# A change to a kernel

A Trainium2 kernel in raw Bass. Each change is traced through the code before it is run; then its result is given, and at the end why.

## The inputs

From the reference program:

~~~python
D_MODEL = 1024
BATCH = 1
SEQ = 1024
DEPTH = 1
MEM_LEN = 256
RWKV_HEAD_DIM = 64
RWKV_WIDTH = D_MODEL // 2
RWKV_HEADS = RWKV_WIDTH // RWKV_HEAD_DIM
DECAY_LORA = 64
ICLR_LORA = 64
GATE_LORA = 160
RWKV_IN = 3 * RWKV_WIDTH + DECAY_LORA + ICLR_LORA + GATE_LORA
RWKV_GN_EPS = 64e-5
DIFF_HEAD_DIM = 64
DIFF_WIDTH = D_MODEL - RWKV_WIDTH
DIFF_HEADS = DIFF_WIDTH // (2 * DIFF_HEAD_DIM)
DIFF_IN = 3 * DIFF_WIDTH
MIX_IN = RWKV_IN + DIFF_IN
Q_BLOCK = 128
CROSS_HEADS = 4
CROSS_HEAD_DIM = D_MODEL // CROSS_HEADS
N_EXPERTS = 32
TOP_K = 4
D_FF_EXPERT = D_MODEL
SWIGLU_LIMIT = 7.0
SWIGLU_ALPHA = 1.702
MOE_BLOCK = 128
NORM_EPS = 1e-5
kernel_name = 'hymba_rwkv7_diffattn_moe_layer'
_drawn_inputs = setup_inputs
def setup_inputs(seed: int = 0) -> dict:
    key = jax.random.key(seed)
    ks = iter(jax.random.split(key, 48))
    f32 = jnp.float32
    L, D, E, F = DEPTH, D_MODEL, N_EXPERTS, D_FF_EXPERT
    C, d = RWKV_WIDTH, DIFF_HEAD_DIM
    def normal(shape, scale):
        return scale * jax.random.normal(next(ks), shape, f32)
    def gain(shape):
        return 1.0 + 0.02 * jax.random.normal(next(ks), shape, f32)
    def uniform(shape, lo, hi):
        return jax.random.uniform(next(ks), shape, f32, lo, hi)
    return {
        'x': normal((BATCH, SEQ, D), 1.0),
        'mem': normal((BATCH, MEM_LEN, D), 1.0),
        'norm_mix_g': gain((L, D)),
        'w_in': normal((L, D, MIX_IN), D ** -0.5),
        'shift_mu': uniform((L, RWKV_IN), 0.0, 1.0),
        'w0': uniform((L, C), -4.0, 1.0),
        'w_decay_up': normal((L, DECAY_LORA, C), 0.5 * DECAY_LORA ** -0.5),
        'a0': normal((L, C), 0.1),
        'w_iclr_up': normal((L, ICLR_LORA, C), ICLR_LORA ** -0.5),
        'w_gate_up': normal((L, GATE_LORA, C), GATE_LORA ** -0.5),
        'k_k': 0.85 + normal((L, C), 0.02),
        'k_a': gain((L, C)),
        'r_k': normal((L, RWKV_HEADS, RWKV_HEAD_DIM), 0.1),
        'lnx_g': gain((L, C)),
        'lnx_b': normal((L, C), 0.01),
        'lambda_q1': normal((L, d), 0.1),
        'lambda_k1': normal((L, d), 0.1),
        'lambda_q2': normal((L, d), 0.1),
        'lambda_k2': normal((L, d), 0.1),
        'subln_g': gain((L, 2 * d)),
        'w_out': normal((L, D, D), D ** -0.5),
        'norm_cross_g': gain((L, D)),
        'norm_mem_g': gain((L, D)),
        'w_cq': normal((L, D, D), D ** -0.5),
        'w_ckv': normal((L, D, 2 * D), D ** -0.5),
        'w_co': normal((L, D, D), D ** -0.5),
        'norm_ffn_g': gain((L, D)),
        'w_router': normal((L, D, E), D ** -0.5),
        'b_router': normal((L, E), 0.01),
        'w1': normal((L, E, D, 2 * F), D ** -0.5),
        'b1': normal((L, E, 2 * F), 0.01),
        'w2': normal((L, E, F, D), F ** -0.5),
        'b2': normal((L, E, D), 0.01),
        'norm_final_g': gain((D,)),
    }
def setup_inputs(seed=0):
    import zlib
    import numpy as np
    out = dict(_drawn_inputs(seed))
    spreads = {}
    factors = {'k_k': 3.499,
     'lnx_b': 6.765,
     'norm_cross_g': 6.26,
     'norm_mem_g': 4.999,
     'b1': 44.927,
     'b2': 51.434,
     'norm_final_g': 8.076,
     'norm_ffn_g': 5.462,
     'b_router': 8.0}
    for name, (base, spread) in spreads.items():
        noise = np.random.default_rng([zlib.crc32(name.encode()), seed]).standard_normal(out[name].shape)
        drawn = base * np.exp(spread * noise) if base else spread * noise
        out[name] = __import__('jax').numpy.asarray(drawn.astype(out[name].dtype))
    for name, factor in factors.items():
        out[name] = (out[name] * factor).astype(out[name].dtype)
    return out
~~~

## The kernel

This version passes the check below. Parts that the changes do not touch are left out, as marked.

~~~python
from contextlib import ExitStack
import numpy as np
import concourse.bass as bass
from concourse import mybir
F32 = mybir.dt.float32
BF16 = mybir.dt.bfloat16
F32R = mybir.dt.float32r
I32 = mybir.dt.int32
U32 = mybir.dt.uint32
ALU = mybir.AluOpType
ACT = mybir.ActivationFunctionType
AX = mybir.AxisListType.X
P = 128
EPS = 1e-5
ds = bass.ds
class Steps:
    def __init__(self, sem, names, back=1):
        self.sem, self.names, self.start = sem, names, max(1, back * len(names))
        self.at = 0
    def round(self):
        self.at = 0
    def value(self, name, i=0):
        return i * len(self.names) + self.start + self.names.index(name) + 1
    def step(self, name):
        self.at %= len(self.names)
        assert self.names[self.at] == name, (self.names[self.at], name)
        self.at += 1
        return self.sem, 1
    def so_far(self, i=0):
        return i * len(self.names) + self.start + self.at
    def end(self, rounds=1):
        return rounds * len(self.names) + self.start
class Scope:
# ... lines 34 to 36 left out
    def sb(self, name, shape, dt=F32):
        return self.ctx.enter_context(self.nc.sbuf_tensor(f"{self.name}_{name}", shape, dt))
    def ps(self, name, shape, dt=F32):
        return self.ctx.enter_context(self.nc.psum_tensor(f"{self.name}_{name}", shape, dt))
    def sem(self, name):
        made = self.nc.alloc_semaphore(f"{self.name}_{name}")
        self.ctx.callback(Scope.spent.append, made)
        return made
# ... lines 45 to 55 left out
def make_constants(nc, S, C):
    C.ident = S.sb("ident", [P, P])
    made = S.steps("pool_made", ["zero", "ident"])
# ... lines 59 to 70 left out
def project_channels(nc, name, w, high, low, results, raw, w_in, factors=None, mu=None, also=()):
    T = 1024
    per = len(results)
    with ExitStack() as ctx:
        S = scope(nc, ctx, name)
# ... lines 76 to 163 left out
    at = 0
# ... lines 165 to 182 left out
def front(nc, I, u, pieces, high, low, kv_rows, places, C, next_w, next_raw, next_in):
    D, TT = 1024, 8
# ... lines 185 to 189 left out
    with ExitStack() as ctx:
        S = scope(nc, ctx, "front")
        gains = S.sb("gains", [P, D])
        mem_gains = S.sb("mem_gains", [P, D])
        rows = S.sb("rows", [P, 2, D])
# ... lines 195 to 198 left out
        sums, mean, root, rstd = (S.sb(n, [P, TT + 2]) for n in ("sums", "mean", "root", "rstd"))
        products = S.sb("lam_products", [P, 2, 64])
        lam_sums = S.sb("lam_sums", [P, 4])
        flipped = S.ps("flipped", [P, 2, D])
# ... lines 203 to 205 left out
        x_in = [S.sem(f"x_in{t}") for t in range(TT)]
# ... lines 207 to 209 left out
        pe_steps = S.steps("pe", ["mem0", "mem1"] + [n for m in range(8) for n in [f"kv{m}"] + [f"turn{t}" for t in turns_after.get(m, [])]] +
                           [f"value{t}" for t in range(TT)])
        act_steps = S.steps("act", ["mem_sum0", "mem_sum1", "mem_root", "mem0", "mem1"] + [f"sum{t}" for t in range(TT)] + ["root"] +
                            [n for m in range(8) for n in [f"kv{m}"] + ([f"split{m - 6}"] if m >= 6 else []) +
                             [f"high{t}" for t in turns_after.get(m, [])]] +
                            ["powers"] + [f"value{t}" for t in range(TT)])
        dve_steps = S.steps("dve", ["mem_mean", "mem_rstd", "mem_rows0", "mem_rows1", "mean", "rstd", "rows0", "rows1"] +
                            [n for t in range(TT) for n in ([f"split{t - 6}"] if t >= 6 else []) + [f"low{t}"] + ([f"rows{t + 2}"] if t + 2 < TT else [])] +
                            ["q_scale", "k_scale", "cross_scale", "product0", "product1", "sums", "difference", "lambda"])
# ... lines 219 to 222 left out
        with nc.Block() as block:
# ... lines 224 to 250 left out
            def _(pe):
                pe.sem_inc(pe_steps.sem, pe_steps.start)
                def turn(slot, name):
# ... lines 254 to 309 left out
                act.wait_ge(dve_steps.sem, dve_steps.value("mean"))
# ... lines 311 to 334 left out
                    dve.tensor_scalar(mean[:, part], sums[:, part], 1.0 / D, EPS, ALU.mult, ALU.add).then_inc(*dve_steps.step(prefix + "mean"))
# ... lines 336 to 376 left out
def diff_attention(nc, q, k, v, heads, oT, C, next_w, next_raw, next_in):
    H, T, B = 4, 1024, 8
    HIDDEN = -1.0e30
    units = [(b, h) for b in range(B) for h in range(H)]
    N = len(units)
    RING = 3
    with ExitStack() as ctx:
        S = scope(nc, ctx, "attn")
# ... lines 385 to 394 left out
        sums, mean, rstd = (stat[:, i * N:(i + 1) * N] for i in range(3))
        gain = S.sb("gain", [P, 1])
        scores = S.ps("scores", [P, 2, T])
        flipped = S.ps("flipped", [P, T])
# ... lines 399 to 478 left out
                dve.tensor_scalar(mean, sums, 1.0 / P, EPS, ALU.mult, ALU.add).then_inc(*normed.step("mean"))
# ... lines 480 to 526 left out
                act.wait_ge(normed.sem, normed.value("mean"))
# ... lines 528 to 585 left out
def rwkv_gates_keys(nc, I, low, u, sig, a, gate, kkn, fall, masks, C):
    T, HEADS, QUARTER = 1024, 8, 256
    with ExitStack() as ctx:
        S = scope(nc, ctx, "keys")
# ... lines 590 to 596 left out
        gather = S.sb("gather", [P, 16, 32])
        spread = S.sb("spread", [32, 16, P])
        root = S.sb("root", [32, QUARTER])
# ... lines 600 to 607 left out
        pe_steps = S.steps("pe", [n for c in range(4) for n in (f"pair{c}", f"sum{c}")] + [f"gate{n}" for n in range(4)] +
                           [f"wide{c}" for c in range(4)])
        act_steps = S.steps("act", ["xwa", "square0", "square1", "xg", "xg2", "sig0", "a0", "square2", "sig1", "a1", "square3", "sig2", "a2", "sig3", "a3",
                                    "root", "gate0", "gate1", "gate2", "gate3"])
        dve_steps = S.steps("dve", ["ones", "zeros", "other"] + [f"k{c}" for c in range(4)] +
                            [n for c in range(2) for n in (f"scan{c}", f"grow{c}")] + ["scan2", "scan3", "floor", "inverse", "grow2", "grow3"] +
                            [f"kkn{c}" for c in range(4)])
# ... lines 615 to 771 left out
                dve.wait_ge(act_steps.sem, act_steps.value("root"))
# ... lines 773 to 782 left out
def rwkv_chunks(nc, u, a, sig, kkn, fall, masks, outputs, gate, C):
    corr_mask, level_mask, blocks, own = masks
    NCH, H, CT = 8, 8, 4
    SIDE, GROUPS = 16, 8
# ... lines 787 to 789 left out
    with ExitStack() as ctx:
        S = scope(nc, ctx, "chunk")
# ... lines 792 to 816 left out
        rows = power[:, 1]
        mean, variance = S.sb("mean", [P, H]), S.sb("variance", [P, H])
# ... lines 819 to 825 left out
        pe_steps = S.steps("products", ["turn", "bonus"] + [f"corr{h}" for h in range(H)] + ["rhs"] + level_names +
                           ["solve", "state", "y"])
        act_steps = S.steps("act", ["v", "k", "b", "rhs"] +
                            [f"l{l}_p{g}" for l in LEVELS for g in groups] + ["solve", "y"])
        pool_steps = S.steps("pool", [f"part{l}" for l in LEVELS])
        dve_steps = S.steps("vector", ["r", "edge", "state_in"] + [f"mask{h}" for h in range(H)] + ["inv", "invT", "bonus"] +
                            [f"l{l}_{w}{g}" for l in LEVELS for g in groups for w in ("s", "t")
                             if not (l == LEVELS[-1] and w == "s")] +
                            ["add0", "add1", "scale0", "scale1"])
# ... lines 835 to 856 left out
        with nc.Block() as block:
# ... lines 858 to 919 left out
            def _(act):
# ... lines 921 to 934 left out
                def root(t):
# ... lines 936 to 938 left out
                    act.wait_ge(pe_out.sem, pe_out.value("turn", t))
# ... lines 940 to 943 left out
                    act.wait_ge(pe_steps.sem, pe_steps.value("turn", i))
# ... lines 945 to 1026 left out
                    dve.tensor_reduce(mean[:].rearrange("p (c g) -> p c g", c=CT), y, AX, ALU.add).then_inc(*dve_out.step("sum"))
                    follows(t)
                    dve.tensor_scalar(mean[:], mean[:], 1.0 / 64, None, ALU.mult).then_inc(*dve_out.step("mean"))
# ... lines 1030 to 1038 left out
                    dve.wait_ge(act_out.sem, act_out.value("root", t))
# ... lines 1040 to 1138 left out
                    pe.wait_ge(dve_out.sem, dve_out.value("rows", t))
# ... lines 1140 to 1239 left out
def project_and_norm(nc, name, lhs, w, x, gain, C, load, high, low, raw, next_w, next_raw, next_in):
    D, T, COLS, TT = 1024, 1024, 256, 8
    PARTS = D // COLS
    LAST = PARTS - 1
    with ExitStack() as ctx:
        S = scope(nc, ctx, name)
# ... lines 1246 to 1248 left out
        rows = S.sb("rows", [P, 2, D])
        junk = S.sb("junk", [P, D])
        sums, mean, root, rstd = (S.sb(n, [P, TT]) for n in ("sums", "mean", "root", "rstd"))
        product = S.ps("product", [P, 4, 512])
        flipped = S.ps("flipped", [P, 2, D])
        w_in = [S.sem(f"w_in{c}") for c in range(2)]
        x_in = [S.sem(f"x_in{t}") for t in range(TT)]
        gain_in = S.sem("gain_in")
        steps_of = range(TT + 3)
        def cell(c, t):
            return f"c{c}_{t}"
        cells = [cell(c, t) for c in range(LAST) for t in range(TT)]
        pe_steps = S.steps("pe", cells + [n for s in steps_of for n in ([cell(LAST, s)] if s < TT else []) +
                                          ([f"turn{s - 2}"] if 0 <= s - 2 < TT else [])])
        act_steps = S.steps("act", ["high0", "w0"] + [f"high{t}" for t in range(1, TT)] + [f"w{c}" for c in range(1, PARTS)] +
                            [n for s in steps_of for n in ([f"root{s - 1}"] if 0 <= s - 1 < TT else []) +
                             ([f"sum{s}"] if s < TT else []) + ([f"out{s - 2}"] if 0 <= s - 2 < TT else [])])
        dve_steps = S.steps("dve", ["low0", "w0"] + [f"low{t}" for t in range(1, TT)] + ["w1"] +
                            [n for c in range(LAST) for n in [cell(c, t) for t in range(TT)] + ([f"w{c + 2}"] if c + 2 < PARTS else [])] +
                            [n for s in steps_of for n in ([cell(LAST, s)] if s < TT else []) +
                             ([f"mean{s - 1}"] if 0 <= s - 1 < TT else []) +
                             ([f"rest{s - 3}"] if 0 <= s - 3 < TT else []) +
                             ([f"rstd{s - 1}", f"rows{s - 1}"] if 0 <= s - 1 < TT else [])])
        with nc.Block() as block:
# ... lines 1273 to 1375 left out
            def _(pe):
                pe.sem_inc(pe_steps.sem, pe_steps.start)
                def products(c, t):
                    now = slice(t * P, (t + 1) * P)
                    n = c * TT + t
                    if t == 0:
                        pe.wait_ge(dve_steps.sem, dve_steps.value(f"w{c}"))
                    if c == 0:
                        pe.wait_ge(dve_steps.sem, dve_steps.value(f"low{t}"))
                    if n >= 4:
                        pe.wait_ge(dve_steps.sem, dve_steps.value(cell((n - 4) // TT, (n - 4) % TT)))
                    to = product[:, n % 4, 0:COLS]
                    for k in range(8):
                        pe.matmul(to, high[:, k, now], w_high[:, c % 2, k, :], start=(k == 0), stop=False)
                        pe.matmul(to, high[:, k, now], w_low[:, c % 2, k, :], start=False, stop=False)
                        ins = pe.matmul(to, low[:, k, now], w_high[:, c % 2, k, :], start=False, stop=(k == 7))
                    ins.then_inc(*pe_steps.step(cell(c, t)))
# ... lines 1393 to 1409 left out
def cross_attention(nc, qT, kT, v, arrived, oT, C, next_w, next_raw, next_in):
    H, M = 4, 256
    with ExitStack() as ctx:
# ... lines 1413 to 1418 left out
        flipped = S.ps("flipped", [P, 2 * H, P])
# ... lines 1420 to 1428 left out
        with nc.Block() as block:
# ... lines 1430 to 1433 left out
            def _(pe):
# ... lines 1435 to 1444 left out
                def turn(t):
# ... lines 1446 to 1516 left out
NE, TOPK, T_ALL = 32, 4, 1024
# ... lines 1518 to 1520 left out
SLOTS = 32 * 6
ROWS = -(-(WINDOW + TOPK * T_ALL + SLOTS) // P) * P
LISTED = -(-(-(-T_ALL // WINDOW) * NE * WINDOW + SLOTS) // P) * P
def project_norm_route(nc, I, across, x, h_rows, row_token, high, low, pieces, loaded, raw, w_in, R, C):
    D, T, COLS, TT = 1024, 1024, 256, 8
    PARTS = D // COLS
    LAST = PARTS - 1
    PAIRED = PARTS - 2
    TABLE = WINDOWS + 2
    w = I["w_co"][0]
    with ExitStack() as ctx:
# ... lines 1532 to 1535 left out
        chosen = S.sb("chosen", [P, TT, TOPK, NE])
# ... lines 1537 to 1541 left out
        sums, mean, root, rstd, total, lead = (S.sb(n, [P, TT]) for n in ("sums", "mean", "root", "rstd", "total", "lead"))
        weights = S.sb("weights", [P, 8, NE])
        base, number, room = (S.sb(n, [P, NE]) for n in ("base", "number", "room"))
        earlier, ones = S.sb("earlier", [P, P]), S.sb("ones", [P, P])
        zeros = S.sb("zeros", [P, LISTED // P], I32)
        logits, member = S.sb("logits", [P, TT, NE]), S.sb("member", [P, TT, NE])
        before = S.sb("before", [P, TT + 1, NE])
        best, index = S.sb("best", [P, TT, 8]), S.sb("index", [P, TT, 8], U32)
        index_f, dest = S.sb("index_f", [P, TT, TOPK]), S.sb("dest", [P, TT, TOPK])
        spot_at = S.sb("spot_at", [P, TT, TOPK], I32)
        place, spot = S.sb("place", [P, TT, NE]), S.sb("spot", [P, 2, TOPK, NE])
        share, listed = S.sb("share", [P, 2, NE], I32), S.sb("listed", [P, 2, NE])
        blocks, blocks_i = S.sb("blocks", [P, NE]), S.sb("blocks_i", [P, NE], I32)
        over, over_i = S.sb("over", [P, NE]), S.sb("over_i", [P, NE], I32)
# ... lines 1556 to 1561 left out
        flipped = S.ps("flipped", [P, 2, D])
        logit = S.ps("logit", [P, 2, NE])
        counted = S.ps("counted", [P, 512])
        rank = counted[:, 0:2 * NE].rearrange("p (j e) -> p j e", e=NE)
        count = counted[:, 2 * NE:3 * NE]
        table = counted[:, P:P + 3 * TABLE].rearrange("p (j w) -> p j w", w=TABLE)
        b_in, router_in, base_in, gain_in = (S.sem(n) for n in ("b_in", "router_in", "base_in", "gain_in"))
# ... lines 1569 to 1575 stand in the diff
        for s in range(TT + 1):
            order += [(PAIRED, s)] if s < TT else []
            order += [(LAST, s - 1)] if s >= 1 else []
# ... lines 1579 to 1595 stand in the diff
                             "offset_at", "source_at", "diagonal0", "diagonal1", "diagonal2",
                             "shift", "rows", "spots", "row_sum", "row_int",
                             "owner_int", "offset_int", "source_int", "gate_sum", "gate_inverse", "gate"])
        with nc.Block() as block:
            @block.sync
            def _(sp):
                def part(c):
                    if c >= 2:
                        sp.wait_ge(dve_steps.sem, dve_steps.value(f"w{c - 2}"))
                    load_column_part(sp, w, raw, w_in, c, COLS)
# ... lines 1606 to 1610 left out
                sp.wait_ge(made.sem, made.value("zeros"))
                sp.dma_start(row_token.rearrange("(p n) a -> p (n a)", p=P), zeros[:]).then_inc(cleared, 16)
                part(2)
# ... lines 1614 to 1626 stand in the diff
            def _(act):
                act.sem_inc(act_steps.sem, act_steps.start)
                def weights_high(c):
                    act.wait_ge(w_in[c % 2], 16 * (c // 2 + 1))
                    if c >= 2:
                        act.wait_ge(pe_steps.sem, pe_steps.value(cell(c - 2, TT - 1)))
                        act.wait_ge(dve_steps.sem, dve_steps.value(f"w{c - 2}"))
                    act.copy(w_high[:, c % 2], raw[:, c % 2]).then_inc(*act_steps.step(f"w{c}"))
                act.copy(high[:, :, 0:P], across[:, :, 0:P]).then_inc(*act_steps.step("high0"))
                weights_high(0)
                for t in range(1, TT):
                    act.copy(high[:, :, t * P:(t + 1) * P], across[:, :, t * P:(t + 1) * P]).then_inc(*act_steps.step(f"high{t}"))
                for c in range(1, PARTS):
                    weights_high(c)
                for s in steps_of:
                    if 0 <= s - 2 < TT:
# ... lines 1643 to 1648 stand in the diff
                        if t >= 1:
# ... lines 1650 to 1660 stand in the diff
                act.wait_ge(raised, 1)
            @block.vector
            def _(dve):
                dve.sem_inc(dve_steps.sem, dve_steps.start)
                gates = R.gate[:].rearrange("p (t j) -> p t j", j=TOPK)
                def weights_low(c):
                    dve.wait_ge(act_steps.sem, act_steps.value(f"w{c}"))
                    if c >= 2:
                        dve.wait_ge(pe_steps.sem, pe_steps.value(cell(c - 2, TT - 1)))
                    dve.tensor_tensor(w_low[:, c % 2], raw[:, c % 2], w_high[:, c % 2].bitcast(F32),
                                      ALU.subtract).then_inc(*dve_steps.step(f"w{c}"))
                def tile_low(t):
                    now = slice(t * P, (t + 1) * P)
                    dve.wait_ge(act_steps.sem, act_steps.value(f"high{t}"))
                    dve.tensor_tensor(low[:, :, now], across[:, :, now], high[:, :, now].bitcast(F32),
                                      ALU.subtract).then_inc(*dve_steps.step(f"low{t}"))
                def add(c, t):
                    dve.wait_ge(pe_steps.sem, pe_steps.value(cell(c, t)))
                    part = slice(t * D + c * COLS, t * D + (c + 1) * COLS)
                    dve.tensor_tensor(x[:, part], x[:, part], product[:, order.index((c, t)) % 2, 0:COLS], ALU.add).then_inc(*dve_steps.step(cell(c, t)))
                def follows():
                    dve.wait_ge(dve_steps.sem, dve_steps.so_far())
                def normalise(t):
                    dve.wait_ge(act_steps.sem, act_steps.value(f"sum{t}"))
                    dve.tensor_scalar(mean[:, t:t + 1], sums[:, t:t + 1], 1.0 / D, EPS, ALU.mult, ALU.add).then_inc(*dve_steps.step(f"mean{t}"))
                    dve.wait_ge(act_steps.sem, act_steps.value(f"root{t}"))
                    dve.reciprocal(rstd[:, t:t + 1], root[:, t:t + 1]).then_inc(*dve_steps.step(f"rstd{t}"))
                    follows()
                    if t == 0:
                        dve.wait_ge(gain_in, 16)
                    if t >= 2:
                        dve.wait_ge(pe_steps.sem, pe_steps.value(f"turn{t - 2}"))
                        dve.wait_ge(regrouped, t - 1)
                    dve.scalar_tensor_tensor(rows[:, t % 2, :], x[:, t * D:(t + 1) * D], rstd[:, t:t + 1], gains,
                                             ALU.mult, ALU.mult).then_inc(*dve_steps.step(f"rows{t}"))
                def select(t):
                    if t == 0:
                        dve.wait_ge(base_in, 16)
                        dve.wait_ge(made.sem, made.end())
                    dve.wait_ge(pe_steps.sem, pe_steps.value(f"logits{t}"))
                    dve.tensor_tensor(logits[:, t, :], logit[:, t % 2, :], base[:], ALU.add).then_inc(*dve_steps.step(f"logits{t}"))
                    follows()
                    dve.max(best[:, t, :], logits[:, t, :]).then_inc(*dve_steps.step(f"best{t}"))
                    follows()
                    dve.max_index(index[:, t, :], best[:, t, :], logits[:, t, :]).then_inc(*dve_steps.step(f"index{t}"))
                    follows()
                    dve.tensor_copy(index_f[:, t, :], index[:, t, 0:TOPK]).then_inc(*dve_steps.step(f"float{t}"))
                    dve.tensor_tensor(gates[:, t, :], best[:, t, 0:TOPK], best[:, t, 0:1].to_broadcast([P, TOPK]),
                                      ALU.subtract).then_inc(*dve_steps.step(f"lead{t}"))
                    follows()
                    dve.tensor_tensor(chosen[:, t], number[:].unsqueeze(1).to_broadcast([P, TOPK, NE]),
                                      index_f[:, t, :].unsqueeze(2).to_broadcast([P, TOPK, NE]), ALU.is_equal).then_inc(*dve_steps.step(f"chosen{t}"))
                    follows()
                    dve.tensor_reduce(member[:, t, :], chosen[:, t].rearrange("p j e -> p e j"), AX, ALU.add).then_inc(*dve_steps.step(f"member{t}"))
                    follows()
                    dve.tensor_tensor(before[:, t + 1, :], before[:, t, :], member[:, t, :], ALU.add).then_inc(*dve_steps.step(f"before{t}"))
                def enlist(t):
                    dve.wait_ge(pe_steps.sem, pe_steps.value(f"rank{t}"))
                    dve.tensor_scalar(share[:, t % 2, :], rank[:, t % 2, :], 1.0 / WINDOW, -(WINDOW - 1) / (2 * WINDOW),
                                      ALU.mult, ALU.add).then_inc(*dve_steps.step(f"share{t}"))
                    dve.tensor_tensor(place[:, t, :], rank[:, t % 2, :], room[:], ALU.add).then_inc(*dve_steps.step(f"place{t}"))
                    follows()
                    dve.scalar_tensor_tensor(listed[:, t % 2, :], share[:, t % 2, :], float((NE - 1) * WINDOW), place[:, t, :],
                                             ALU.mult, ALU.add).then_inc(*dve_steps.step(f"listed{t}"))
                    follows()
                    dve.tensor_tensor(spot[:, t % 2], chosen[:, t], listed[:, t % 2, :].unsqueeze(1).to_broadcast([P, TOPK, NE]),
                                      ALU.mult).then_inc(*dve_steps.step(f"spot{t}"))
                    follows()
                    dve.tensor_reduce(dest[:, t, :], spot[:, t % 2], AX, ALU.add).then_inc(*dve_steps.step(f"dest{t}"))
                    follows()
                    dve.tensor_copy(spot_at[:, t, :], dest[:, t, :]).then_inc(*dve_steps.step(f"at{t}"))
# ... lines 1732 to 1736 left out
                for c in range(PAIRED):
# ... lines 1738 to 1740 left out
                    if c == 0:
                        dve.wait_ge(pe_steps.sem, pe_steps.value("biases"))
                        dve.tensor_copy(R.bias[:, 0:16, :], flipped[:, 0, 0:512].rearrange("p (n e) -> p n e", e=NE)).then_inc(*dve_steps.step("bias_up"))
                        dve.tensor_copy(R.bias[:, 16:24, :], flipped[:, 0, 512:768].rearrange("p (n e) -> p n e", e=NE)).then_inc(*dve_steps.step("bias_down"))
                        follows()
                        linear = R.bias[:, 0:16, :].rearrange("p (u l) e -> p u l e", l=2)[:, :, 1, :]
# ... lines 1747 to 1762 stand in the diff
                dve.tensor_copy(counts[:], count).then_inc(*dve_steps.step("count"))
                follows()
                dve.tensor_scalar(blocks[:], counts[:], 1.0 / WINDOW, (WINDOW - 1) / (2 * WINDOW), ALU.mult, ALU.add).then_inc(*dve_steps.step("round"))
                dve.tensor_scalar(over[:], counts[:], -float(NARROW), 0.0, ALU.add, ALU.max).then_inc(*dve_steps.step("over"))
# ... lines 1767 to 1773 left out
                dve.tensor_tensor_scan(first[:, 1:NE + 1], ones[:, 0:NE], blocks[:], 0.0, ALU.mult, ALU.add).then_inc(*dve_steps.step("scan"))
                dve.tensor_tensor_scan(begin[:, 1:NE + 1], ones[:, 0:NE], counts[:], 0.0, ALU.mult, ALU.add).then_inc(*dve_steps.step("begin"))
# ... lines 1776 to 1778 left out
                dve.tensor_copy(R.first[:], first[:]).then_inc(*dve_steps.step("first"))
                dve.tensor_copy(over[:], over_i[:]).then_inc(*dve_steps.step("over_float"))
                follows()
                dve.tensor_tensor(R.middle[:], first[:, 0:NE], over[:], ALU.add).then_inc(*dve_steps.step("middle"))
                dve.scalar_tensor_tensor(shift[:, 0, :], blocks[:], -float(WINDOW), counts[:], ALU.mult, ALU.add).then_inc(*dve_steps.step("delta"))
                dve.tensor_scalar(shift[:, 1, :], blocks[:], -float(NE * WINDOW), float(WINDOW), ALU.mult, ALU.add).then_inc(*dve_steps.step("skip"))
# ... lines 1785 to 1821 left out
            def _(pe):
                pe.sem_inc(pe_steps.sem, pe_steps.start)
                def products(c, t):
                    now = slice(t * P, (t + 1) * P)
                    n = order.index((c, t))
                    if t == 0:
                        pe.wait_ge(dve_steps.sem, dve_steps.value(f"w{c}"))
                    if c == 0:
                        pe.wait_ge(dve_steps.sem, dve_steps.value(f"low{t}"))
                    if n >= 2:
                        pe.wait_ge(dve_steps.sem, dve_steps.value(cell(*order[n - 2])))
                    to = product[:, n % 2, 0:COLS]
                    for k in range(8):
                        pe.matmul(to, high[:, k, now], w_high[:, c % 2, k, :], start=(k == 0), stop=False)
                        pe.matmul(to, high[:, k, now], w_low[:, c % 2, k, :], start=False, stop=False)
                        ins = pe.matmul(to, low[:, k, now], w_high[:, c % 2, k, :], start=False, stop=(k == 7))
                    ins.then_inc(*pe_steps.step(cell(c, t)))
                for c in range(PAIRED):
                    for t in range(TT):
                        products(c, t)
                    if c == 0:
                        pe.wait_ge(b_in, 32)
                        for n in range(24):
# ... lines 1845 to 1847 left out
                                source = b2_rows[:, (n - 16) * P:(n - 15) * P]
                            ins = pe.transpose(flipped[:, 0, n * NE:(n + 1) * NE], source, C.ident[0:NE, 0:NE])
                        ins.then_inc(*pe_steps.step("biases"))
# ... lines 1851 to 1868 stand in the diff
                        if t >= 1:
                            pe.wait_ge(dve_steps.sem, dve_steps.value(f"logits{t - 1}"))
# ... lines 1871 to 1885 stand in the diff
                pe.matmul(table.rearrange("p j w -> p (j w)"), ones[:], diagonal[:].rearrange("p j w -> p (j w)"),
                          start=True, stop=True).then_inc(*pe_steps.step("table"))
            @block.gpsimd
            def _(pool):
                pool.sem_inc(made.sem, made.start)
                pool.memset(zeros[:], 0).then_inc(*made.step("zeros"))
                pool.iota(number[:], pattern=[[1, NE]], base=0, channel_multiplier=0,
                          allow_small_or_imprecise_dtypes=True).then_inc(*made.step("number"))
                pool.iota(room[:], pattern=[[WINDOW, NE]], base=0, channel_multiplier=0,
                          allow_small_or_imprecise_dtypes=True).then_inc(*made.step("room"))
                pool.iota(R.token[:], pattern=[[4 * P, TT]], base=0, channel_multiplier=4).then_inc(*made.step("token"))
                pool.memset(ones[:], 1.0).then_inc(*made.step("ones"))
                pool.memset(earlier[:], 1.0).then_inc(*made.step("earlier"))
                pool.wait_ge(made.sem, made.so_far())
                pool.affine_select(out=earlier[:], in_=earlier[:], compare_op=ALU.is_ge, fill=0.0,
                                   base=-1, pattern=[[1, P]], channel_multiplier=-1).then_inc(*made.step("triangle"))
# ... lines 1902 to 1909 stand in the diff
                        if t >= 2:
# ... lines 1911 to 1932 stand in the diff
        lin = S.sb("lin", [P, 2, 2, N])
        sig = S.sb("sig", [P, 2, 2, N])
        bias = S.sb("bias", [P, 24])
        yT = S.sb("yT", [P, 8, SLOTS])
        spark = S.sb("spark", [1, 2])
# ... lines 1938 to 1948 stand in the diff
                                                   for w in ("glu0_", "lin0_", "glu1_", "lin1_", "both", "hid")])
        dve_x = S.steps("x_turned", ["x"])
        dve_y = S.steps("y_turned", ["y"])
        quarters = h_rows.rearrange("t (q n) -> (t q) n", q=4)
        def windows_of(eng, e):
            lo = eng.value_load(R.first[0:1, ds(e, 1)], min_val=0, max_val=WINDOWS)
            hi = eng.value_load(R.first[0:1, ds(e + 1, 1)], min_val=1, max_val=WINDOWS)
            return lo, hi
        last_use = ["up1", "up3", "up5", "up7", "down3", "down7"]
        with nc.Block() as block:
            @block.sync
            def _(sp):
                def load(e, c, r):
# ... lines 1962 to 1966 left out
                    sp.dma_start(raw[c], source.rearrange("a (k p) n -> p (a k) n", p=P)).then_inc(loaded[c], 16)
                def store(r):
                    sp.wait_ge(dve_y.sem, dve_y.value("y", r))
                    at = sp.value_load(R.offset[0:1, ds(r, 1)], min_val=0, max_val=N + TOPK * T_ALL)
# ... lines 1971 to 1976 stand in the diff
                        load(e, 4, r)
                        load(e, 5, r)
                        following = sp.value_load(R.owner[0:1, ds(r + 2, 1)], min_val=0, max_val=NE - 1)
# ... lines 1980 to 1983 left out
                last = sp.value_load(R.first[0:1, NE:NE + 1], min_val=1, max_val=WINDOWS)
# ... lines 1985 to 1989 left out
            def _(pool):
                def gather(r):
                    row = pool.value_load(R.source[0:1, ds(r + 1, 1)], min_val=0, max_val=LISTED - SLOTS)
                    for q in range(4):
                        pool.dma_start(index[32 * q:32 * q + 32, 0, :], row_token[ds(row, SLOTS), :].rearrange("(g j) a -> j (g a)", j=32),
                                       allow_slow_non_contiguous=True).then_inc(index_in, 16)
                    pool.wait_ge(index_in, r * 64 + 64)
                    pool.tensor_tensor(index[:, 1, :], index[:, 0, :], quarter[:], ALU.add).then_inc(numbered, 1)
                    pool.wait_ge(numbered, r + 5)
                    pool.wait_ge(dve_x.sem, dve_x.value("x", r - 1))
                    pool.sem_inc(held, 1)
# ... lines 2001 to 2010 stand in the diff
                        gather(r + 1)
            @block.scalar
# ... lines 2013 to 2137 left out
def combine(nc, I, x, y_rows, out, R, C):
    D, TT, SLOTS = 1024, 8, 8
    with ExitStack() as ctx:
# ... lines 2141 to 2150 left out
        N = TT * TOPK
# ... lines 2152 to 2212 left out
def build(nc, I, out, stop=99):
    C = Constants()
    Scope.spent = []
    with ExitStack() as top:
        G = scope(nc, top, "g")
# ... lines 2218 to 2220 left out
        across = G.sb("across", [P, 8, 1024])
        yT, oT = across[:, 0:4, :], across[:, 4:8, :]
        w_in = I["w_in"][0]
        with ExitStack() as mix:
            M = scope(nc, mix, "m")
            u = M.sb("u", [P, 12, 1024])
            with ExitStack() as c:
# ... lines 2228 to 2237 left out
                raw = S.sb("raw", [P, 2, 8, P])
# ... lines 2239 to 2242 left out
                project_channels(nc, "rkv", w_rkv, high, low, [u[:, n, :] for n in range(12)] + [low_rank[:, n, :] for n in range(3)],
                                 raw, rkv_in, mu=C.vector["mu"])
# ... lines 2245 to 2258 left out
        W = scope(nc, top, "held")
        raw = W.sb("raw", [P, 2, 8, 256])
        first_raw = raw[:, 0].rearrange("p k n -> p (k n)").rearrange("p (j k n) -> p j k n", j=2, k=8)
        w_out_in, q_in, w_co_in = ([W.sem(f"{n}{j}") for j in range(2)] for n in ("w_out_in", "q_in", "w_co_in"))
        with ExitStack() as c:
            H = scope(nc, c, "hc")
            high, low = H.sb("high", [P, 8, 1024], F32R), H.sb("low", [P, 8, 1024], F32R)
            project_and_norm(nc, "w_out", across, I["w_out"][0], x, I["norm_cross_g"][0], C, load=I["x"][0], high=high, low=low,
                             raw=raw, next_w=I["w_cq"][0], next_raw=first_raw, next_in=q_in)
# ... lines 2268 to 2271 left out
            arrived = S.sem("arrived")
# ... lines 2273 to 2280 left out
        R = Constants()
        R.gate = G.sb("gate", [P, 8 * TOPK])
        R.row = G.sb("row", [P, 8 * TOPK], I32)
        R.token = G.sb("token", [P, 8], I32)
        R.first = G.sb("first", [P, NE + 2], I32)
        R.middle = G.sb("middle", [P, NE], I32)
        h_rows = nc.dram_tensor("h_rows", [T_ALL, 1024], F32).ap()
        row_token = nc.dram_tensor("row_token", [LISTED, 1], I32).ap()
        y_rows = nc.dram_tensor("y_rows", [ROWS, 1024], F32).ap()
        R.bias = G.sb("bias", [P, 24, NE])
        R.owner = G.sb("owner", [P, WINDOWS + 2], I32)
# ... lines 2292 to 2297 stand in the diff
        pieces = G.sb("pieces", [P, 4, 8, 512])
        project_norm_route(nc, I, across, x, h_rows, row_token, high, low, pieces, loaded, raw, w_co_in, R, C)
        raw = [pieces[:, n] for n in range(4)]
        raw += [across[:, 4 * n:4 * n + 4, :].rearrange("p a (b n) -> p (a b) n", n=512) for n in range(2)]
        if stop < 8:
            return
        experts(nc, I, h_rows, row_token, y_rows, raw, loaded, R, C)
        combine(nc, I, x, y_rows, out, R, C)
# ... lines 2306 to 2321 left out
~~~

## The check

Each version is built for the chip and then run in the instruction-level simulator with its race detector on. The run must end, and the outputs must be finite and agree with the reference within bounds. A version can fail by a data race, a semaphore race, a deadlock, NaN or inf, wrong values, a read of memory that it has not written, or a refusal by the build. The simulator fills memory that was never written with NaN and refuses most reads of bytes that still belong to an earlier tile. The race detector takes semaphore waits and drains, with what follows from them, as order. Queue order serves between TensorE's matmuls and transposes, except in the row-tile case below; on another engine it does not order a compute instruction's write after an earlier compute instruction's read, whatever the distance. It also counts as data races, when nothing orders them, two engines on one PSUM bank and 32-partition quadrant, reads included; two matmuls from different row tiles of one tiling mode into one bank and quadrant; and two Pool instructions in which different Q7 cores both read or both write the same 16 partitions, the cores being counted from each operand's start partition. A wait on an engine's compute instruction covers its earlier compute instructions. Most reads of SBUF or PSUM bytes last written under another tensor's name are refused, padding included.

## Change 1, to the kernel above

~~~diff
--- before.py
+++ after.py
@@ -1569,7 +1569,7 @@
         cleared, regrouped, scattered, raised = (S.sem(n) for n in ("cleared", "regrouped", "scattered", "raised"))
         rows_out = [S.sem(f"rows_out{j}") for j in range(2)]
         made = S.steps("made", ["zeros", "number", "room", "token", "ones", "earlier", "triangle", "window"])
-        steps_of = range(TT + 5)
+        steps_of = range(TT + 3)
         def cell(c, t):
             return f"c{c}_{t}"
         order = [(c, t) for c in range(PAIRED) for t in range(TT)]
@@ -1579,17 +1579,18 @@
         def at(s, back, *names):
             return [f"{n}{s - back}" for n in names] if 0 <= s - back < TT else []
         pe_steps = S.steps("pe", [n for c in range(PAIRED) for n in [cell(c, t) for t in range(TT)] + (["biases"] if c == 0 else [])] +
-                           [n for s in steps_of for n in at(s, 0, f"c{PAIRED}_") + at(s, 1, f"c{LAST}_") +
-                            at(s, 3, "turn") + at(s, 4, "logits") + at(s, 5, "rank")] +
+                           [n for s in steps_of for n in at(s, 0, f"c{PAIRED}_") + at(s, 2, "turn") + at(s, 1, f"c{LAST}_") +
+                            at(s, 3, "rank") + at(s, 2, "logits")] +
                            ["count", "table"])
         act_steps = S.steps("act", ["high0", "w0"] + [f"high{t}" for t in range(1, TT)] + [f"w{c}" for c in range(1, PARTS)] +
-                            [n for s in steps_of for n in at(s, 2, "root") + at(s, 1, "sum") + at(s, 3, "out")])
+                            [n for s in steps_of for n in at(s, 2, "root", "out") + at(s, 1, "sum")])
         dve_steps = S.steps("dve", ["low0", "w0"] + [f"low{t}" for t in range(1, TT)] + ["w1"] +
                             [n for c in range(PAIRED) for n in [cell(c, t) for t in range(TT)] + [f"w{c + 2}"] +
                              (["bias_up", "bias_down", "linear", "none"] if c == 0 else [])] +
-                            [n for s in steps_of for n in at(s, 0, f"c{PAIRED}_") + at(s, 1, f"c{LAST}_") + at(s, 2, "mean", "rstd", "rows") +
-                             at(s, 4, "logits", "best", "index", "float", "lead", "chosen", "member", "before") +
-                             at(s, 5, "share", "place", "listed", "spot", "dest", "at")] +
+                            [n for s in steps_of for n in at(s, 2, "mean", "rstd", "rows") +
+                             at(s, 3, "logits", "best", "index", "float", "lead", "chosen", "member", "before") +
+                             at(s, 0, f"c{PAIRED}_") + at(s, 1, f"c{LAST}_") +
+                             at(s, 3, "share", "place", "listed", "spot", "dest", "at")] +
                             ["zero", "begin_zero", "count", "round", "over", "int", "over_round", "least", "over_int", "scan", "begin",
                              "unused", "first", "over_float", "middle", "delta", "skip", "begun",
                              "owner", "moved", "skipped", "owner_last", "offset", "source",
@@ -1614,13 +1615,19 @@
                 part(3)
                 sp.wait_ge(dve_steps.sem, dve_steps.value(f"w{LAST}"))
                 sp.dma_start(gains, row_to_all(I["norm_ffn_g"][0])).then_inc(gain_in, 16)
-                for t in range(TT):
+                def keep_rows(t):
                     sp.wait_ge(regrouped, t + 1)
                     sp.dma_start(h_rows[t * P:(t + 1) * P, :], quarters[:, t % 2, :]).then_inc(rows_out[t % 2], 16)
-                sp.wait_ge(pe_steps.sem, pe_steps.value(cell(LAST, TT - 1)))
-                for c in range(4):
+                def piece(c):
                     sp.dma_start(pieces[:, c], I["w1"][0][0, :, c * 512:(c + 1) * 512]
                                  .rearrange("(k p) n -> p k n", p=P)).then_inc(loaded[c], 16)
+                for t in range(TT - 1):
+                    keep_rows(t)
+                sp.wait_ge(pe_steps.sem, pe_steps.value(cell(LAST, TT - 1)))
+                piece(0)
+                keep_rows(TT - 1)
+                for c in range(1, 4):
+                    piece(c)
                 for j in range(2):
                     sp.wait_ge(rows_out[j], 16 * (TT // 2))
             @block.scalar
@@ -1643,6 +1650,9 @@
                         t = s - 2
                         act.wait_ge(dve_steps.sem, dve_steps.value(f"mean{t}"))
                         act.activation(root[:, t:t + 1], mean[:, t:t + 1], ACT.Sqrt).then_inc(*act_steps.step(f"root{t}"))
+                        act.wait_ge(pe_steps.sem, pe_steps.value(f"turn{t}"))
+                        act.copy(across[:, :, t * P:(t + 1) * P],
+                                 flipped[:, t % 2, :].rearrange("p (k n) -> p k n", n=P)).then_inc(*act_steps.step(f"out{t}"))
                     if 0 <= s - 1 < TT:
                         t = s - 1
                         act.wait_ge(dve_steps.sem, dve_steps.value(cell(LAST, t)))
@@ -1650,11 +1660,6 @@
                             act.wait_ge(act_steps.sem, act_steps.value(f"sum{t - 1}"))
                         act.activation(junk, x[:, t * D:(t + 1) * D], ACT.Square,
                                        accum_out=sums[:, t:t + 1]).then_inc(*act_steps.step(f"sum{t}"))
-                    if 0 <= s - 3 < TT:
-                        t = s - 3
-                        act.wait_ge(pe_steps.sem, pe_steps.value(f"turn{t}"))
-                        act.copy(across[:, :, t * P:(t + 1) * P],
-                                 flipped[:, t % 2, :].rearrange("p (k n) -> p k n", n=P)).then_inc(*act_steps.step(f"out{t}"))
                 act.wait_ge(act_steps.sem, act_steps.end())
                 act.wait_ge(dve_steps.sem, dve_steps.value(f"lead{TT - 1}"))
                 act.activation(R.gate[:], R.gate[:], ACT.Exp).then_inc(raised, 1)
@@ -1747,16 +1752,16 @@
                         dve.tensor_scalar(linear, linear, 1.0, None, ALU.add).then_inc(*dve_steps.step("linear"))
                         dve.memset(before[:, 0, :], 0.0).then_inc(*dve_steps.step("none"))
                 for s in steps_of:
+                    if 0 <= s - 2 < TT:
+                        normalise(s - 2)
+                    if 0 <= s - 3 < TT:
+                        select(s - 3)
                     if s < TT:
                         add(PAIRED, s)
                     if 0 <= s - 1 < TT:
                         add(LAST, s - 1)
-                    if 0 <= s - 2 < TT:
-                        normalise(s - 2)
-                    if 0 <= s - 4 < TT:
-                        select(s - 4)
-                    if 0 <= s - 5 < TT:
-                        enlist(s - 5)
+                    if 0 <= s - 3 < TT:
+                        enlist(s - 3)
                 dve.memset(first[:], 0.0).then_inc(*dve_steps.step("zero"))
                 dve.memset(begin[:], 0.0).then_inc(*dve_steps.step("begin_zero"))
                 dve.wait_ge(pe_steps.sem, pe_steps.value("count"))
@@ -1851,18 +1856,27 @@
                 for s in steps_of:
                     if s < TT:
                         products(PAIRED, s)
-                    if 0 <= s - 1 < TT:
-                        products(LAST, s - 1)
-                    if 0 <= s - 3 < TT:
-                        t = s - 3
+                    if 0 <= s - 2 < TT:
+                        t = s - 2
                         pe.wait_ge(dve_steps.sem, dve_steps.value(f"rows{t}"))
                         if t >= 2:
                             pe.wait_ge(act_steps.sem, act_steps.value(f"out{t - 2}"))
                         for k in range(8):
                             ins = pe.transpose(flipped[:, t % 2, k * P:(k + 1) * P], rows[:, t % 2, k * P:(k + 1) * P], C.ident[:])
                         ins.then_inc(*pe_steps.step(f"turn{t}"))
-                    if 0 <= s - 4 < TT:
-                        t = s - 4
+                    if 0 <= s - 1 < TT:
+                        products(LAST, s - 1)
+                    if 0 <= s - 3 < TT:
+                        t = s - 3
+                        if t == 0:
+                            pe.wait_ge(made.sem, made.end())
+                        pe.wait_ge(dve_steps.sem, dve_steps.value(f"before{t}"))
+                        if t >= 1:
+                            pe.wait_ge(dve_steps.sem, dve_steps.value(f"place{t - 1}"))
+                        pe.matmul(rank[:, t % 2, :], earlier[:], member[:, t, :], start=True, stop=False)
+                        pe.matmul(rank[:, t % 2, :], ones[:], before[:, t, :], start=False, stop=True).then_inc(*pe_steps.step(f"rank{t}"))
+                    if 0 <= s - 2 < TT:
+                        t = s - 2
                         pe.wait_ge(act_steps.sem, act_steps.value(f"out{t}"))
                         if t == 0:
                             pe.wait_ge(router_in, 16)
@@ -1871,15 +1885,6 @@
                         for k in range(8):
                             ins = pe.matmul(logit[:, t % 2, :], across[:, k, t * P:(t + 1) * P], weights[:, k, :], start=(k == 0), stop=(k == 7))
                         ins.then_inc(*pe_steps.step(f"logits{t}"))
-                    if 0 <= s - 5 < TT:
-                        t = s - 5
-                        if t == 0:
-                            pe.wait_ge(made.sem, made.end())
-                        pe.wait_ge(dve_steps.sem, dve_steps.value(f"before{t}"))
-                        if t >= 1:
-                            pe.wait_ge(dve_steps.sem, dve_steps.value(f"place{t - 1}"))
-                        pe.matmul(rank[:, t % 2, :], earlier[:], member[:, t, :], start=True, stop=False)
-                        pe.matmul(rank[:, t % 2, :], ones[:], before[:, t, :], start=False, stop=True).then_inc(*pe_steps.step(f"rank{t}"))
                 pe.wait_ge(dve_steps.sem, dve_steps.value(f"place{TT - 1}"))
                 pe.matmul(count, ones[:], before[:, TT, :], start=True, stop=True).then_inc(*pe_steps.step("count"))
                 pe.wait_ge(dve_steps.sem, dve_steps.value("diagonal2"))
@@ -1902,8 +1907,11 @@
                 pool.iota(window[:], pattern=[[0, 1]], base=-1, channel_multiplier=1,
                           allow_small_or_imprecise_dtypes=True).then_inc(*made.step("window"))
                 pool.wait_ge(made.sem, made.end())
+                for q in range(4):
+                    pool.memset(R.quarter[32 * q:32 * q + 32, :], q).then_inc(R.numbered, 1)
+                pool.wait_ge(R.numbered, 4)
                 pool.wait_ge(cleared, 16)
-                for s in range(2, TT + 5):
+                for s in range(2, TT + 3):
                     if 0 <= s - 2 < TT:
                         t = s - 2
                         pool.wait_ge(dve_steps.sem, dve_steps.value(f"rows{t}"))
@@ -1911,22 +1919,31 @@
                             pool.wait_ge(rows_out[t % 2], 16 * (t // 2))
                         pool.tensor_copy(quarters[:, t % 2, :].rearrange("p (b c i) -> p b c i", b=4, i=32),
                                          rows[:, t % 2, :].rearrange("p (c b i) -> p b c i", b=4, i=32)).then_inc(regrouped, 1)
-                    if 0 <= s - 5 < TT:
-                        t = s - 5
+                    if 0 <= s - 3 < TT:
+                        t = s - 3
                         pool.wait_ge(dve_steps.sem, dve_steps.value(f"at{t}"))
                         for j in range(TOPK):
                             pool.indirect_dma_start(row_token, bass.IndirectOffsetOnAxis(ap=spot_at[:, t, j:j + 1], axis=0),
                                                     R.token[:, t:t + 1], None).then_inc(scattered, 16)
                 pool.wait_ge(scattered, 16 * TT * TOPK)
+                for q in range(4):
+                    pool.dma_start(R.index[32 * q:32 * q + 32, 0, :], row_token[0:SLOTS, :].rearrange("(g j) a -> j (g a)", j=32),
+                                   allow_slow_non_contiguous=True).then_inc(R.index_in, 16)
+                pool.wait_ge(R.index_in, 64)
+                pool.tensor_tensor(R.index[:, 1, :], R.index[:, 0, :], R.quarter[:], ALU.add).then_inc(R.numbered, 1)
+                pool.wait_ge(R.numbered, 5)
+                for j in range(2):
+                    pool.wait_ge(rows_out[j], 16 * (TT // 2))
+                for g in range(SLOTS // 32):
+                    pool.indirect_dma_start(R.arrived[:, g, :], None, h_rows.rearrange("t (q n) -> (t q) n", q=4),
+                                            bass.IndirectOffsetOnAxis(ap=R.index[:, 1, g:g + 1], axis=0)).then_inc(R.x_in, 16)
 def experts(nc, I, h_rows, row_token, y_rows, raw, loaded, R, C):
     D, UNITS = 1024, 8
     LIMIT, ALPHA = 7.0, 1.702
     N, GROUPS = WINDOW, SLOTS // 32
     with ExitStack() as ctx:
         S = scope(nc, ctx, "experts")
-        index = S.sb("index", [P, 2, GROUPS], I32)
-        quarter = S.sb("quarter", [P, GROUPS], I32)
-        x = S.sb("x", [P, GROUPS, 256])
+        index, quarter, x = R.index, R.quarter, R.arrived
         xs = S.sb("xs", [P, 8, SLOTS])
         hs = S.sb("hs", [P, 8, N])
         glu = S.sb("glu", [P, 2, 2, N])
@@ -1938,11 +1955,10 @@
         y = S.sb("y", [P, GROUPS, 256])
         up = S.ps("up", [P, 4, 512])
         down = S.ps("down", [P, 4, 512])
-        index_in, x_in, y_out = S.sem("index_in"), S.sem("x_in"), S.sem("y_out")
+        index_in, x_in, numbered, y_out = R.index_in, R.x_in, R.numbered, S.sem("y_out")
         cleared = S.sem("cleared")
         held = S.sem("held")
         pe_steps = S.steps("multiplied", [f"up{u}" for u in range(UNITS)] + [f"down{n}" for n in range(8)])
-        numbered = S.sem("numbered")
         act_hidden = S.steps("act_hidden", ["set"] + [f"sig{c}" for c in range(4)])
         act_y = S.steps("act_y", [f"d{n}" for n in range(8)])
         dve_hidden = S.steps("hidden", ["bias"] + [f"{w}{c}" for c in range(4)
@@ -1971,6 +1987,7 @@
                     for q in range(4):
                         sp.dma_start(y_rows[ds(at, SLOTS), q * 256:(q + 1) * 256].rearrange("(g j) n -> j g n", j=32),
                                      y[32 * q:32 * q + 32]).then_inc(y_out, 16)
+                sp.wait_ge(x_in, 16 * GROUPS)
                 with sp.Fori(0, NE) as e:
                     lo, hi = windows_of(sp, e)
                     with sp.Fori(lo, hi) as r:
@@ -2001,10 +2018,6 @@
                     for g in range(GROUPS):
                         pool.indirect_dma_start(x[:, g, :], None, quarters,
                                                 bass.IndirectOffsetOnAxis(ap=index[:, 1, g:g + 1], axis=0)).then_inc(x_in, 16)
-                for q in range(4):
-                    pool.memset(quarter[32 * q:32 * q + 32, :], q).then_inc(numbered, 1)
-                pool.wait_ge(numbered, 4)
-                gather(0)
                 with pool.Fori(0, NE) as e:
                     lo, hi = windows_of(pool, e)
                     with pool.Fori(lo, hi) as r:
@@ -2292,6 +2305,9 @@
         R.offset = G.sb("offset", [P, WINDOWS + 2], I32)
         R.source = G.sb("source", [P, WINDOWS + 2], I32)
         loaded = [G.sem(f"loaded{n}") for n in range(6)]
+        R.index, R.quarter = G.sb("index", [P, 2, SLOTS // 32], I32), G.sb("quarter", [P, SLOTS // 32], I32)
+        R.arrived = raw[:, 1, 0:SLOTS // 32, :]
+        R.index_in, R.x_in, R.numbered = G.sem("index_in"), G.sem("x_in"), G.sem("numbered")
         with ExitStack() as c:
             H = scope(nc, c, "w_co")
             high, low = H.sb("high", [P, 8, 1024], F32R), H.sb("low", [P, 8, 1024], F32R)
~~~

### Trace

1. Hunks in order.
- `steps_of` shrinks to `range(TT + 3)`. The step lists `pe_steps`, `act_steps` and `dve_steps` are reordered.
- SP: `keep_rows` and `piece` become helpers, and `piece(0)` goes ahead of the last `keep_rows`.
- ACT: `out{t}` moves next to `root{t}`.
- DVE: normalise and select go ahead of the adds; enlist goes last with lag 3.
- PE: turn (lag 2) goes between the two products, then rank (lag 3) and logits (lag 2).
- Pool: quarter memsets, scatter at lag 3, and the first token gather into `R.index` and `R.arrived`.
- experts: `index`, `quarter`, `x`, `index_in`, `x_in` and `numbered` come from `R`; SP gains a wait on `x_in`; `gather(0)` and its memsets go.
- build: `R.index`, `R.quarter`, three semaphores, and `R.arrived` as a view of `raw[:, 1]`.

2. Do the step lists match the issue order? PE issues P(s), turn(s-2), L(s-1), rank(s-3), logits(s-2), and its list says the same. ACT issues root, out, sum, as listed. DVE issues mean, rstd, rows, the eight names of select, P, L, then the six names of enlist, as listed. The last s is 10, so lag 3 reaches t = 7 and lag 2 stops at s = 9. No `step` assertion fires.

3. Does the reordering make a cycle? Take s = 5.
- DVE `normalise(3)` needs `sum3` (ACT step 4, after the DVE add L3 of step 4), `root3` (needs only `mean3`), `turn1` (PE step 3) and `regrouped >= 2` (Pool step 3).
- `select(2)` needs `logits2`, the last of PE step 4. That needs `out2` (ACT step 4), which needs `turn2` (PE step 4), which needs `rows2` (DVE step 4).
- `add(PAIRED, 5)` needs PE P5, which needs DVE P4 of step 4. L4 needs DVE L3, and PE reaches it after turn3, which needs `rows3`, already issued in DVE step 5.
- `enlist(2)` needs `rank2`, which needs `before2` (same DVE step, earlier) and `place1` (DVE step 4).
Every edge points backwards.

4. First and last trips. At s = 2, `normalise(0)` needs `sum0`, which needs add L0 from DVE step 1. At s = 3, `rank0` waits for `made.end()`, and Pool reaches all eight `made` steps before any wait on DVE. At s = 8, L7's entry two back in `order` is P7, added on DVE in that step before L7. At s = 10 only select(7), rank7 and enlist(7) remain. This closes.

5. PSUM banks.
- `flipped[:, t % 2]`: turn t waits for `out{t-2}`. The bias copies precede `rows0` on DVE, and `follows()` after `bias_down` makes DVE wait for them.
- `logit`: PE waits for DVE `logits{t-1}` before writing t.
- `counted`: rank t waits for `place{t-1}`, which covers the earlier share read; `count` waits for `place7`; `table` waits for `diagonal2`.
- `product` keeps its two-back wait.
The Trainium skill's PSUM page asks for ordering by bank and quadrant, and each pair here has a semaphore.

6. SBUF reuse in the tail. `rows` slot t waits for `turn{t-2}` and `regrouped >= t-1`. ACT writes `across` tile t after `turn{t}`, which follows the DVE `low{t}` that waited for `high{t}`, so earlier readers are done. `share`, `listed` and `spot` have two slots with several `follows()` between uses. This holds with the new order.

7. Can SP and Pool block each other? SP runs keep_rows(0..6), then waits for PE L7, which needs DVE P7 and PE turn6. The seventh regroup needs `rows6` and the `rows_out[0]` count 48 from tiles 0, 2 and 4, all issued. After `piece(0)`, keep_rows(7) needs Pool step 9, which needs `rows7` and `rows_out[1] >= 48`. Pool's later wait for 64 on both semaphores follows its own last regroup. Nothing circular. `piece(0)` still follows the wait on L7, so the last `high`/`low` products are over.

8. The early gather. Scatter DMAs are waited with `scattered >= 16 * TT * TOPK`. The index DMAs are waited with `index_in >= 64`, the add with `numbered >= 5`, and `h_rows` with both `rows_out` counts at 64. The DMA page of the Trainium skill says only a full completion count shows that data has landed; these are full counts. The memsets use four disjoint partition ranges and are waited at 4 before the add reads `R.quarter`. The add is int32 throughout and lies in SBUF, legal on Pool.

9. Is row 0 the right source for window 0? Listed rows start at `e * WINDOW` for share 0. `windows_of` declares first[e + 1] to be at least 1, so with e = 0 expert 0 owns window 0. `piece` likewise loads expert 0 unconditionally. Its list starts at row 0, so `row_token[0:SLOTS]` is that window; unfilled entries are the cleared zeros. The table arithmetic is partly left out, but nothing printed contradicts this.

10. Is `raw[:, 1]` free? Its last weight part is c = 3, read by ACT `w3` and DVE `w3`, the latter waiting for the former. Pool waits for `at7`, far later on DVE. If `gains`, `junk` or `quarters` are views of `raw` (their lines are left out), they are covered too: `junk` by `sum7` before `mean7`, `gains` by `rows7`, `quarters` by the two `rows_out` waits. `R.arrived` is a view of the same tensor, so the name agrees, and `W` belongs to `top`, so it outlives experts. The shape is [P, 6, 256], as `x` was. New persistent space is 72 bytes against 6 KiB removed from experts.

11. Counts handed to experts. After the early gather, `index_in` = 64, `numbered` = 5 and `x_in` = 96. In the loop `gather(1)` waits for 128 and 6, which its own increments supply. The new SP wait for `x_in >= 96` needs all six gathers; the next ones come only after `x` of round 0. Closed.

12. The removed `gather(0)` also held `pool.wait_ge(dve_x.sem, ...)`, met by the start value, and `pool.sem_inc(held, 1)`. So `held` ends one lower: after loop trip r it is r + 1, formerly r + 2. Does a waiter need the old count? No printed line waits on `held`, but lines of experts are left out. A threshold of r + 1 in trip r is still met, since gather(r + 1) depends only on the turned x of round r; r + 2 would stall the last trip. The printed lines do not decide it, so it stays a hang risk.

13. Weighing: the schedule has no cycle, banks and buffers are ordered, and the early gather is fully waited. The riskiest new access is the gather into `R.arrived`, closed by `pool.wait_ge(rows_out[j], 16 * (TT // 2))` and the chain through `at7`. The missing `held` increment is the one open point and would show as a hang. The forecast is a pass, with that reserve.

Verdict before the run: it passes the check (chance of passing: 60 in 100).

### Result

The version passed the check. It also gave the right result on a Trainium2 chip.

## Why change 1 passed

A near version failed with a data race:

~~~text
RaceCondition: Serialization hazard (Pool instruction with Q7 core 2 writing SBUF partitions 32-47 then Pool instruction with Q7 core 0 writing SBUF partitions 32-47): the earlier instruction is Pool instruction #307 and engine Pool is only synchronized with Pool instructions through #305 when the current instruction issues; two Q7 cores both reading, or both writing, the same 16 SBUF partitions at the same time can corrupt data and hang the Pool engine (seen on trn2 hardware). Make the Pool engine wait for the earlier instruction's completion before it issues the current one.
Earlier instruction:
[cut]
~~~

From that version to this one:

~~~diff
--- before.py
+++ after.py
@@ -1907,7 +1907,8 @@
                 pool.iota(window[:], pattern=[[0, 1]], base=-1, channel_multiplier=1,
                           allow_small_or_imprecise_dtypes=True).then_inc(*made.step("window"))
+                pool.wait_ge(made.sem, made.end())
                 for q in range(4):
                     pool.memset(R.quarter[32 * q:32 * q + 32, :], q).then_inc(R.numbered, 1)
-                pool.wait_ge(made.sem, made.end())
+                pool.wait_ge(R.numbered, 4)
                 pool.wait_ge(cleared, 16)
                 for s in range(2, TT + 3):
@@ -1929,5 +1930,4 @@
                     pool.dma_start(R.index[32 * q:32 * q + 32, 0, :], row_token[0:SLOTS, :].rearrange("(g j) a -> j (g a)", j=32),
                                    allow_slow_non_contiguous=True).then_inc(R.index_in, 16)
-                pool.wait_ge(R.numbered, 4)
                 pool.wait_ge(R.index_in, 64)
                 pool.tensor_tensor(R.index[:, 1, :], R.index[:, 0, :], R.quarter[:], ALU.add).then_inc(R.numbered, 1)
~~~

The easiest place to break is the move of the quarter memsets into Pool's stream. By the message, two Q7 cores writing the same 16 partitions must be separated by a wait for the earlier instruction's completion, even where the buffers differ.

Cores are counted from an operand's start. The memset with q = 1 starts at partition 32, so its core 0 writes 32-47. A full-width write from partition 0, such as the `affine_select` into `earlier` or the `window` iota, puts core 2 there.

The near version issued the memsets before `pool.wait_ge(made.sem, made.end())`. Its message reports exactly core 2, then core 0, writing 32-47, with Pool synchronized only through #305 when the earlier instruction is #307. The later one is likely the q = 1 memset and #307 one of those two writers; the cut message does not name them.

Here that `made.end()` wait precedes the memsets. They do not clash with one another: each uses cores 0 and 1 on its own 32 partitions.

`pool.wait_ge(R.numbered, 4)` directly afterwards covers the other side, the regrouping `pool.tensor_copy` into `quarters`, which starts at partition 0 as well. The near version waited on `numbered` only after the loop, so that second pair was exposed too; its run stopped earlier, so this is not run. The run on the chip gave the right result.

The trace in hindsight. The forecast was right, but not for the deciding reason. Step 8 closes the memsets with "four disjoint partition ranges" and the later add, and never compares cores with the full-width Pool writes before them or the regroup copy after them.

Step 4 has two false claims. P7 is not "added on DVE in that step before L7": it is added at s = 7, L7 at s = 8. And "only select(7), rank7 and enlist(7) remain" at s = 10 is wrong, since Pool also scatters tile 7 there.

Step 12 left open whether a left-out line waits on `held`; the pass settles that no such wait stalls in this run. Step 9 rested partly on left-out table arithmetic and step 10 on unseen views of `raw`; the run showed no fault in either.

To carry over. When Pool memsets that start at partitions 32, 64 or 96 are moved among Pool instructions that start at partition 0, count the Q7 cores from each start and check for a completion wait both before and after them, even if the buffers differ.
